# FFN, gated-delta, sparse-attention and short-convolution layers over 256 tokens

A Trainium2 kernel in Tile, and a series of changes to it. Each change is traced through the code, then its result is given.

The kernel runs a plan of transformer steps on 256 tokens and keeps the activations in the SBUF tile `x`. `Weights` streams weight pieces through four `raw` slots and splits all but the kept ones into a high and a low float32r part for the matmuls. In `gdn`, `Dense` issues one slice of a projection per step into `acc` banks and then pumps a list of generator tails that convolve, normalise, invert and gate the results. The tails share the `t2` slots and the `mid` PSUM banks; `lanes` also uses two DRAM tiles, `db` and `di`. Tracked dependences between tiles order the engines, and each tag's slots pass on in the order of first writes.

## The inputs

The reference program's inputs, by name, type and shape:

~~~text
x: float32 [1, 256, 1024]
positions: int32 [1, 256]
ffn_norm: float32 [4, 2, 1024]
ffn_w_gate_up: float32 [4, 2, 1024, 5632]
ffn_w_down: float32 [4, 2, 2816, 1024]
mixer_norm: float32 [4, 1024]
gdn_w_in: float32 [2, 1024, 4112]
gdn_conv_w: float32 [2, 4, 3072]
gdn_A_log: float32 [2, 8]
gdn_dt_bias: float32 [2, 8]
gdn_out_norm: float32 [2, 128]
gdn_w_out: float32 [2, 1024, 1024]
sc_w_in: float32 [1, 1024, 3072]
sc_conv_w: float32 [1, 3, 1024]
sc_w_out: float32 [1, 1024, 1024]
nsa_w_in: float32 [1, 1024, 2608]
nsa_q_norm: float32 [1, 64]
nsa_k_norm: float32 [1, 3, 64]
nsa_cmp_pe: float32 [1, 2, 32, 64]
nsa_cmp_w1: float32 [1, 2, 2048, 256]
nsa_cmp_b1: float32 [1, 2, 256]
nsa_cmp_w2: float32 [1, 2, 256, 64]
nsa_cmp_b2: float32 [1, 2, 64]
nsa_w_out: float32 [1, 1024, 1024]
~~~

## The kernel

This version passes the check below. Parts that the changes do not touch are left out, as marked.

~~~python
from contextlib import ExitStack
import concourse.bass as bass
import concourse.tile as tile
from concourse import mybir
from concourse._compat import with_exitstack
F32 = mybir.dt.float32
F32R = mybir.dt.float32r
BF16 = mybir.dt.bfloat16
I32 = mybir.dt.int32
AF = mybir.ActivationFunctionType
OP = mybir.AluOpType
AX = mybir.AxisListType
D = 1024
S = 256
DFF = 2816
KT = D // 128
FT = DFF // 128
EPS = 1e-6
ROPE_THETA = 10000.0
PI, TWO_PI = 3.1415925, 6.283185307179586
TWO_PI_PARTS = (6.28125, 0.0019350051879882812, 3.0199159819e-07)
ROUND = 12582912.0
GELU = 0.7978845608028654
GDN_ORDER = "k0 v0 k1 v1 g0 g1 q0 q1".split()
class Weights:
    ROOM, LOADS = 6, 4
    def __init__(self, tc, ctx):
        self.nc = tc.nc
        self.raw_pool = ctx.enter_context(tc.tile_pool(name="raw", bufs=self.LOADS))
        self.part_pool = ctx.enter_context(tc.tile_pool(name="parts", bufs=self.ROOM))
        self.srcs, self.halves, self.last, self.kept = [], [], {}, set()
        self.raw, self.parts = {}, {}
        self.loaded = self.high = self.low = self.retired = self.freed = 0
    def add(self, srcs, halves):
        first, piece = len(self.srcs), len(self.halves) // 2
        self.srcs += srcs
        for n, view in halves:
            self.last[first + n] = len(self.halves)
            self.halves.append((first + n, view))
        return list(range(piece, len(self.halves) // 2))
    def keep(self, srcs):
# ... lines 42 to 45 left out
    def plain(self, c):
        return self.raw[c]
# ... lines 48 to 51 left out
    def free(self):
        while self.freed < self.loaded and self.freed not in self.kept and self.last[self.freed] < self.low:
            self.freed += 1
        self.load()
    @staticmethod
    def view(t, dims):
# ... lines 58 to 60 left out
        names = "abc"[:len(dims)]
        return t[:, :n].rearrange(f"p ({' '.join(names)}) -> p {' '.join(names)}", **dict(zip(names, dims)))
    def load(self):
        while self.loaded < min(self.freed + self.LOADS, len(self.srcs)):
            src = self.srcs[self.loaded]
            raw = self.view(self.raw_pool.tile([128, 2048], F32, name="raw"), src.shape[1:])
            if len(src.shape) == 4:
                n = src.shape[3] // (1 if self.loaded else 2)
                for c in range(0, src.shape[3], n):
                    for b in range(src.shape[2]):
                        self.nc.sync.dma_start(raw[:, :, b, c:c + n], src[:, :, b, c:c + n])
            else:
                self.nc.sync.dma_start(raw, src)
            self.raw[self.loaded] = raw
            self.loaded += 1
# ... lines 76 to 78 left out
    def hi(self):
        g = self.high
        if g >= len(self.halves) or g >= self.retired + self.ROOM or self.halves[g][0] >= self.loaded:
            return
        raw = self.half(g)
        self.parts[g] = [self.view(self.part_pool.tile([128, 1024], F32R, name=x), raw.shape[1:])
# ... lines 85 to 87 left out
    def lo(self, engine=None):
        g = self.low
        if g >= self.high:
            return
        (engine or self.nc.vector).tensor_sub(self.parts[g][1], self.half(g), self.parts[g][0])
        self.low += 1
        self.free()
    def ahead(self, i, engine=None):
        while self.high < min(2 * i + 2, len(self.halves), self.retired + self.ROOM):
            before = self.high
            self.hi()
            self.lo(engine)
            if self.high == before:
                break
        while self.low < self.high:
            self.lo(engine)
    def use(self, i):
# ... lines 105 to 107 left out
    def retire(self, i):
        self.retired = 2 * i + 2
# ... lines 110 to 113 left out
def kernel_body(ctx, tc, plan, a, out):
    nc = tc.nc
    ctx.enter_context(tc.manual_schedule())
    const = ctx.enter_context(tc.tile_pool(name="const", bufs=1))
    big = ctx.enter_context(tc.tile_pool(name="big", bufs=1))
    work = ctx.enter_context(tc.tile_pool(name="work", bufs=2))
    psum = ctx.enter_context(tc.tile_pool(name="psum", bufs=1, space=bass.MemoryType.PSUM))
    W = Weights(tc, ctx)
    def bank(tag="acc"):
        return psum.tile([128, 512], F32, name=tag, tag=tag, bufs=4)
    def mid():
        return bank("mid")
    def b8(dt, name, shape=(KT, S)):
        return big.tile([128, *shape], dt, name=name, tag="b8", bufs=10)
    def t2(name, shape=(2, S), dt=F32):
        return work.tile([128, *shape], dt, name=name, tag="t2", bufs=8)
    def add_pairs(w):
        w = w.rearrange("(k p) (t n) -> p k t n", p=128, t=2)
        ids = []
        for c in range(0, w.shape[3], 256):
            ids += W.add([w[:, h:h + 4, :, c:c + 256] for h in (0, 4)],
                         [(h, lambda r, s=s: r[:, :, :, s * 128:(s + 1) * 128]) for s in range(2) for h in range(2)])
        return ids
    def add_rows(w, rows):
        w = w.rearrange("(k p) n -> p k n", p=128)
        ids = []
        for c in range(0, rows // 128, 2):
            ids += W.add([w[:, c:c + 2]], [(0, lambda r, s=s: r[:, s:s + 1]) for s in range(2)])
        return ids
    def add_cols(w, c0, n):
        w = w.rearrange("(k p) n -> p k n", p=128)
        ids = []
        for c in range(c0, c0 + n, 512):
            ids += W.add([w[:, h:h + 4, c:c + 512] for h in (0, 4)],
                         [(h, lambda r, s=s: r[:, :, s * 256:(s + 1) * 256]) for s in range(2) for h in range(2)])
        return ids
    def add_wide(w, c):
        w = w.rearrange("(k p) n -> p k n", p=128)
        return W.add([w[:, h:h + 4, c:c + 512] for h in (0, 4)],
                     [(h, lambda r, s=s: r[:, 2 * s:2 * s + 2]) for h in range(2) for s in range(2)])
    steps = []
    for kind, layer, i in plan:
        if kind == "ffn":
            steps.append((add_pairs(a["ffn_w_gate_up"][layer, i]), add_rows(a["ffn_w_down"][layer, i], DFF)))
        if kind == "gdn":
            w = a["gdn_w_in"][i]
            units = {}
            for u in GDN_ORDER:
                c = D * "qkvg".index(u[0]) + 512 * int(u[1])
                units[u] = (add_wide if u[0] == "g" else add_cols)(w, *([c] if u[0] == "g" else [c, 512]))
            steps.append((units, add_rows(a["gdn_w_out"][i], D)))
        if kind == "nsa":
            w = a["nsa_w_in"][i]
            w1 = a["nsa_cmp_w1"][i].rearrange("s (h m p) n -> s h p m n", h=2, p=128)
            steps.append((add_wide(w, 1536), add_wide(w, 2048), add_wide(w, 0), add_cols(w, 1024, 512),
                          add_wide(w, 512), W.keep([w1[0, 0], w1[0, 1]]), W.keep([w1[1, 0], w1[1, 1]]),
                          add_rows(a["nsa_w_out"][i], D)))
        if kind == "sc":
            w = a["sc_w_in"][i]
            steps.append((add_pairs(w[:, D:]), add_cols(w, 0, D), add_rows(a["sc_w_out"][i], D)))
    xin = b8(F32, "xin", (2, D))
    norm_rows = t2("norm_rows", (128,))[:96]
    nc.sync.dma_start(norm_rows[:64], a["ffn_norm"].rearrange("l i (k p) -> (l i k) p", p=128))
    nc.scalar.dma_start(norm_rows[64:], a["mixer_norm"].rearrange("l (k p) -> (l k) p", p=128))
    for c in range(0, D, 512):
        nc.sync.dma_start(xin[:, :, c:c + 512], a["x"][0, :, c:c + 512].rearrange("(t p) d -> p t d", p=128))
    W.load()
    ij = const.tile([128, 128], I32, name="ij")
    nc.gpsimd.iota(ij, pattern=[[1, 128]], base=0, channel_multiplier=-1)
    ident = const.tile([128, 128], F32, name="ident")
    nc.vector.tensor_scalar(ident, ij, 0.0, None, op0=OP.is_equal)
    ones = const.tile([128, 128], F32, name="ones")
    nc.vector.memset(ones, 1.0)
    neghalf = const.tile([128, 16], F32, name="neghalf")
# ... lines 188 to 192 left out
    x = const.tile([128, KT, S], F32, name="x")
# ... lines 194 to 196 left out
    norms = const.tile([128, 96], F32, name="norms")
# ... lines 198 to 200 left out
    def norm_start():
        n = Normed()
        n.hi, n.lo = b8(F32R, "xhi"), b8(F32R, "xlo")
        n.sq = b8(F32, "sq")
        return n
    def norm_hi(n, k, col, squares=True):
# ... lines 207 to 210 left out
    def norm_square(n, k):
        nc.scalar.activation(n.sq[:, k:k + 2], x[:, k:k + 2], AF.Square)
# ... lines 213 to 219 left out
    def norm_sums(n):
        p = bank()
        for t in range(2):
            nc.tensor.matmul(p[:, t:t + 1], n.sq[:, 0, t * 128:(t + 1) * 128], ones[:, :1], start=True, stop=True)
        n.r = work.tile([128, 2], F32, name="rcol")
        nc.vector.tensor_scalar(n.r, p[:, :2], 1.0 / D, EPS, op0=OP.mult, op1=OP.add)
        nc.gpsimd.tensor_tensor(n.r, n.r, neghalf[:, :2], op=OP.pow)
    def norm_rows(n):
# ... lines 228 to 233 left out
        n.rb = work.tile([128, S], F32, name="rb")
# ... lines 235 to 239 left out
    def pair(tag="acc"):
        return bank(tag).rearrange("p (s t) -> p s t", s=2)
    def rest(steps):
        while True:
            try:
                next(steps)
            except StopIteration as end:
                return end.value
    def output(k):
# ... lines 249 to 254 left out
        nc.vector.tensor_copy(o[:, 1], p[:, 1])
        nc.sync.dma_start(out[0, :, k * 128:(k + 2) * 128].rearrange("(t p) c -> p t c", p=128), o)
    def add_rows_steps(pieces, inputs, ktiles, scale, next_col, engine=None):
        outs = [pair("mid") for _ in range(4)]
        nn = None
        for q, j in enumerate(pieces):
            last = q == len(pieces) - 1
            W.use(j)
            if last:
                nn = norm_start()
            for kk, m in ([(kk, m) for m in range(0, KT, 2) for kk in range(2)] if last else
                          [(kk, m) for kk in range(2) for m in range(0, KT, 2)]):
                k = 2 * q + kk
# ... lines 268 to 297 left out
    def add_rows_out(*args):
        return rest(add_rows_steps(*args))
# ... lines 300 to 309 left out
    def two_cols(j, acc, ks, n):
        for k in ks:
# ... lines 312 to 314 left out
            for s in range(2):
                mm3(acc[:, s], (hi[:, s], lo[:, s]), (n.hi[:, k], n.lo[:, k]), k == 0 and s == 0, k == KT - 1)
    def dense(j, n):
        acc = pair()
        W.use(j)
# ... lines 320 to 322 left out
        return acc
    def two_first(pieces, n):
        accs = [dense(pieces[0], n), pair()]
        W.use(pieces[1])
# ... lines 327 to 337 left out
        return accs
    def ffn(pieces, n, next_col, loads):
        gu, dn = pieces
        hh, hl = [], []
# ... lines 342 to 369 left out
    sc_taps = const.tile([128, 24], F32, name="sc_taps")
# ... lines 371 to 376 left out
    def sc(pieces, n, next_col):
# ... lines 378 to 397 left out
        rb2 = work.tile([128, S], F32, name="rb2", bufs=1)
# ... lines 399 to 416 left out
    G = Gdn()
    dram = ctx.enter_context(tc.tile_pool(name="dram", bufs=1, space=bass.MemoryType.DRAM))
    def small(name, shape, dt=F32):
        return work.tile([128, *shape], dt, name=name, bufs=1)
    def gdn_masks():
# ... lines 422 to 430 left out
        def before(n, name):
            p, c, d = (ff[:, q] for q in range(3))
            m = const.tile([128, 128], F32, name=name)
# ... lines 434 to 439 left out
        G.half = const.tile([128, 4], F32, name="half")
# ... lines 441 to 443 left out
        G.odd = const.tile([128, 1], F32, name="oddlane")
        nc.vector.tensor_copy(G.odd, p[:, :1])
        G.tri = const.tile([128, 128], F32, name="tri")
        nc.vector.tensor_scalar(G.tri, ij, 0.0, None, op0=OP.is_ge)
        if not hasattr(G, "identb"):
            G.identb = const.tile([128, 128], BF16, name="identb")
            nc.vector.tensor_copy(G.identb, ident)
        G.neg = const.tile([128, 2, 128], BF16, name="trineg")
# ... lines 452 to 475 left out
    def gdn_decays(g, n):
        p = mid()[:16, :S]
        for k in range(KT):
            mm3(p, [v[:, k] for v in g.ab], (n.hi[:, k], n.lo[:, k]), k == 0, k == KT - 1)
        c = t2("abrows", (S,))[:16]
        nc.scalar.activation(c, p, AF.Copy)
        yield
        p = mid()[:, :32].rearrange("p (t c) -> p t c", t=2)
        for t in range(2):
            nc.tensor.transpose(p[:, t], c[:, t * 128:(t + 1) * 128], ident[:16, :16])
        rh = small("rh", (2,))
        nc.vector.tensor_scalar(rh, n.r, 0.5, None, op0=OP.mult)
        z, th = small("gz", (2, 8)), small("gth", (2, 8))
        for t in range(2):
            nc.vector.scalar_tensor_tensor(z[:, t], p[:, t, :8], n.r[:, t:t + 1], g.rows[:, 1],
                                           op0=OP.mult, op1=OP.add)
            nc.scalar.activation(th[:, t], p[:, t, 8:], AF.Tanh, scale=rh[:, t:t + 1])
        az, e = small("gaz", (2, 8)), small("ge", (2, 8))
        nc.vector.scalar_tensor_tensor(az, z, -1.0, z, op0=OP.mult, op1=OP.max)
        nc.scalar.activation(e, az, AF.Exp, scale=-1.0)
        eA = small("geA", (8,))
        nc.scalar.activation(eA, g.rows[:, 0], AF.Exp)
        nc.gpsimd.tensor_scalar(z, z, 0.0, None, op0=OP.max)
        yield
        g.beta = small("gbeta", (2, 8))
        nc.gpsimd.tensor_scalar(g.beta, th, 0.5, 0.5, op0=OP.mult, op1=OP.add)
        s, s2, q = small("gs", (2, 8)), small("gs2", (2, 8)), small("gq", (2, 8))
        nc.vector.tensor_scalar(q, e, 2.0, None, op0=OP.add)
        nc.vector.reciprocal(q, q)
        nc.vector.tensor_mul(s, e, q)
        nc.vector.tensor_mul(s2, s, s)
        nc.vector.tensor_scalar(q, s2, -2.0 / 15, None, op0=OP.mult)
        for d in (13, 11, 9, 7, 5, 3):
            nc.vector.scalar_tensor_tensor(q, q, -2.0 / d, s2, op0=OP.add, op1=OP.mult)
        nc.vector.scalar_tensor_tensor(q, q, -2.0, s, op0=OP.add, op1=OP.mult)
        nc.gpsimd.tensor_sub(q, q, z)
        g.g = small("gg", (2, 8))
        nc.gpsimd.tensor_mul(g.g, q, eA[:, None, :].to_broadcast([128, 2, 8]))
        yield
        p = mid()[:, :32].rearrange("p (x t h) -> p x t h", x=2, t=2)
        nc.tensor.matmul(p[:, 0], G.tri, g.g, start=True, stop=True)
        nc.tensor.matmul(p[:, 1], ones, g.g, start=True, stop=True)
        g.ngc, g.egc, g.ekd = small("ngc", (2, 8)), small("egc", (8,)), small("ekd", (8,))
        nc.vector.tensor_scalar(g.ngc, p[:, 0], -1.0, None, op0=OP.mult)
        nc.scalar.activation(g.egc, p[:, 0, 1], AF.Exp)
        nc.vector.tensor_add(g.ekd, p[:, 1, 0], g.ngc[:, 0])
        nc.scalar.activation(g.ekd, g.ekd, AF.Exp)
        yield
    def converted(k, engine=None, other=None):
# ... lines 525 to 528 left out
        if k == 6:
            W.lo(other)
    def tiles(j, n, engine=None, other=None):
        acc = pair()
        W.use(j)
        for k in range(KT):
            if k:
                yield
            two_cols(j, acc, [k], n)
            converted(k, engine, other)
        W.retire(j)
        return [acc]
    class Dense:
        def __init__(self, work):
            self.tails, self.done = [], 0
            self.steps, self.finished = self.run(work), False
        def run(self, work):
            for products, tail in work:
                acc = yield from products
                self.tails.append(tail(acc))
                yield
            self.finished = True
        def pump(self):
            self.tails = [t for t in self.tails if next(t, self) is not self]
        def fill(self, steps):
            for _ in range(steps):
                next(self.steps, None)
                self.done += 1
                self.pump()
        def until(self, step):
            self.fill(max(0, step - self.done))
        def meet(self, condition):
            while not condition():
                self.fill(1)
        def products(self):
            for _ in self.steps:
                self.done += 1
                self.pump()
    def l2(name, shape=(2, S), dt=F32):
        return work.tile([128, *shape], dt, name=name, tag="l2", bufs=5)
    def wait(steps):
        for _ in range(steps):
            yield
    LD = 10
    F1 = 2
    QW = 1
    VW = 0
    F2 = 3
    F3 = 3
    F4 = 3
    LK = 20
    LQ = 4
    LV = 12
    LM = 7
    LI = 3
    LS = 8
    LT = 5
    LP = 2
    LE = 0
    LF = 5
    C1 = 2
    C2 = 6
    C3 = 1
    def conv(t, taps, tiles, o):
        for s, m in enumerate(tiles):
            nc.scalar.activation(o[:, s], t[:, s], AF.Copy, scale=taps[:, 72 + m:73 + m])
        yield from wait(C1)
        for s, m in enumerate(tiles):
            for j in (1, 2, 3):
                c = (3 - j) * 24 + m
                nc.vector.scalar_tensor_tensor(o[:, s, j:], t[:, s, :S - j], taps[:, c:c + 1], o[:, s, j:],
                                               op0=OP.mult, op1=OP.add)
        yield from wait(C2)
    def four(tag="mid"):
        return bank(tag).rearrange("p (x c) -> p x c", x=4)
    def gdn(pieces, n, next_col, g):
        units, outs = pieces
        ss = small("ss", (2, 4, 2, 2))
        cq, n2, sv = small("gcq", (2, 4, 2)), small("n2", (2, 4, 2)), small("gsv", (2, 8))
        done, H = set(), []
        iv, ivt = b8(F32, "giv", (16, 128)), b8(F32, "givt", (16, 128))
        for half in range(2):
            h = Gdn()
            h.keys = h.roots = h.values = 0
            h.ga = b8(F32, "ga", (4, 2, 2, 128))
            k = b8(F32, "gk", (4, 4, 128))
            h.k2 = k[:, :2]
            h.kd, h.kE, h.qd = (k[:, q] for q in range(3))
            h.iv, h.ivt = iv[:, 8 * half:8 * half + 8], ivt[:, 8 * half:8 * half + 8]
            h.K, h.sv = [None, None], sv[:, half]
            h.gates = [k[:, 3]]
            H.append(h)
        def scaled(acc):
            while not hasattr(n, "rb"):
                yield
            t = t2("g_t")
            nc.vector.tensor_mul(t, acc, n.rb[:, None, :].to_broadcast([128, 2, S]))
            yield
            return t
        def two_heads():
            return mid().rearrange("p (x t c) -> p x t c", x=2, t=2)
        def turned(x):
            p = two_heads()
            for e in range(2):
                for t in range(2):
                    nc.tensor.transpose(p[:, e, t], x[:, e, t * 128:(t + 1) * 128], ident)
            return p
        def products(k, x):
            p = two_heads()
            for e in range(2):
                for t in range(2):
                    c = slice(t * 128, (t + 1) * 128)
                    nc.tensor.matmul(p[:, e, t], k[:, e, c], x[:, e, c], start=True, stop=True)
            return p
        def squares(p, f, e, s):
            junk = t2("g_junk", (128,))
            for x in range(2):
                for t in range(2):
                    nc.scalar.activation(junk, p[:, x, t], AF.Square, accum_out=ss[:, f, e + x, t, s:s + 1])
        def decayed(p):
# ... lines 649 to 659 left out
            for x in range(2):
                h = 2 * p + x
                for t in range(2):
                    nc.scalar.activation(f.ga[:, e + x, t, 0], pg[:, x, t], AF.Exp, bias=g.ngc[:, t, h:h + 1])
            done.add(("decays", p))
            yield
        def keys_in(p, acc):
            q, e = p // 2, 2 * (p % 2)
            f = H[q]
            t = yield from scaled(acc)
            k = f.K[p % 2] = l2("g_k")
            while "steps" not in done:
                yield
            yield from conv(t, g.taps, (8 + 2 * p, 9 + 2 * p), k)
# ... lines 674 to 676 left out
            yield from wait(LT)
            while ("decays", p) not in done:
                yield
            pk = turned(k)
# ... lines 681 to 688 left out
            yield from wait(LS)
            nc.gpsimd.tensor_tensor(f.sv[:, 2 * e:2 * e + 4], m, G.half[:, :4], op=OP.pow)
            f.roots += 2
            yield from wait(LK)
            for x in range(2):
                h = 2 * p + x
                nc.scalar.activation(f.kd[:, e + x], f.kd[:, e + x], AF.Copy, scale=g.ekd[:, h:h + 1])
                nc.scalar.activation(f.kE[:, e + x], f.kE[:, e + x], AF.Copy, scale=g.egc[:, h:h + 1])
        def queries_in(p, acc):
            q, e = p // 2, 2 * (p % 2)
            f = H[q]
            t = yield from scaled(acc)
            while QW and "lanes" not in done:
                yield
            o = t2("g_q")
            yield from conv(t, g.taps, (2 * p, 2 * p + 1), o)
            while ("decays", 3) not in done:
                yield
            nc.scalar.activation(o, o, AF.Silu)
            yield from wait(LQ)
            pk = turned(o)
            pa = products(f.K[p % 2], o)
            nc.gpsimd.tensor_mul(f.qd[:, e:e + 2], o[:, :, 128:], f.qd[:, e:e + 2])
            yield
            squares(pk, q, e, 0)
            nc.vector.tensor_mul(f.ga[:, e:e + 2, :, 0], pa, f.ga[:, e:e + 2, :, 0])
            done.add(("queries", p))
        def room(h):
            if not hasattr(h, "v"):
                w = b8(F32, "gv", (16, 128))
                h.v, h.S = w[:, :8], w[:, 8:12]
                h.gates.append(w[:, 12:])
        def values_in(p, acc):
            f, e = H[p // 2], 2 * (p % 2)
            t = yield from scaled(acc)
            while VW and "lanes" not in done:
                yield
            o = t2("g_vc")
            yield from conv(t, g.taps, (16 + 2 * p, 17 + 2 * p), o)
            while ("decays", 3) not in done or f.roots < e + 2:
                yield
            nc.scalar.activation(o, o, AF.Silu)
            yield from wait(LV)
            pv = turned(o)
            room(f)
            yield
            for x in range(2):
                for t in range(2):
                    c = 2 * (e + x) + t
                    nc.scalar.activation(f.v[:, c], pv[:, x, t], AF.Copy, scale=f.sv[:, c:c + 1])
            f.values += 1
        def gates_in(q, accs):
            h = H[q]
            while ("decays", 3) not in done:
                yield
            room(h)
            for t in range(2):
                nc.scalar.activation(h.gates[t], accs[t].rearrange("p (e c) -> p e c", e=4), AF.Silu,
                                     scale=n.r[:, t:t + 1])
                yield
            done.add(("gates", q))
        def lanes():
            db = dram.tile([4, 16, 32, 32], F32, name="db", bufs=2)
            di = dram.tile([2, 4, 16, 16, 32], F32, name="di", bufs=2)
            d, nD = small("gD", (2, 4, 2)), small("gnD", (2, 8))
            for q in range(2):
                h = H[q]
                while h.keys < 4:
                    yield
                nc.vector.reciprocal(d[:, q], n2[:, q])
                nc.vector.tensor_mul(d[:, q], d[:, q], g.beta[:, :, 4 * q:4 * q + 4].rearrange("p t h -> p h t"))
                h.D = d[:, q].rearrange("p h t -> p (h t)")
                nc.vector.tensor_scalar(nD[:, q], h.D, -1.0, None, op0=OP.mult)
                h.B = h.ga.rearrange("p h t s c -> p (h t) s c")[:, :, 1]
                nc.vector.tensor_mul(h.B, h.B, nD[:, q, :, None].to_broadcast([128, 8, 128]))
                yield from wait(2)
                for b in range(4):
                    r = slice(32 * b, 32 * b + 32)
                    (nc.sync if q else nc.scalar).dma_start(db[b, 8 * q:8 * q + 8].rearrange("m e c -> e m c"), h.B[r, :, r])
                if q == 0:
                    yield
            V, T = (H[1].ivt[:, 4 * x:4 * x + 4].rearrange("p x (y c) -> p (x y) c", c=32) for x in range(2))
            nc.gpsimd.iota(T.bitcast(I32), pattern=[[-2, 16], [1, 32]], base=0, channel_multiplier=0)
            nc.vector.tensor_copy(V, T.bitcast(I32))
            nc.vector.tensor_scalar(V, V, G.odd[:, :1], None, op0=OP.is_equal)
            yield from wait(4)
            M = H[0].ivt
            nc.gpsimd.memset(iv, 0.0)
            flat = db.rearrange("b m e c -> (b m) (e c)")
            for r in range(2):
                nc.scalar.dma_start(M[64 * r:64 * r + 64].rearrange("p x c -> p (x c)"), flat)
            yield from wait(LM)
            M = M.rearrange("p x (y c) -> p (x y) c", c=32)
            T = T.rearrange("p e c -> p (e c)")
            for k in range(31):
                e, c = k // 2 + 1, 31 - k
                if e == 1:
                    nc.vector.scalar_tensor_tensor(V[:, 0, k + 1:], M[:, k, k + 1:], V[:, 0, k:k + 1],
                                                   V[:, 0, k + 1:], op0=OP.mult, op1=OP.add)
                    continue
                t = T[:, :e * c].rearrange("p (e c) -> p e c", c=c)
                nc.vector.tensor_mul(t, M[:, k:k + 1, k + 1:].to_broadcast([128, e, c]),
                                     V[:, :e, k:k + 1].to_broadcast([128, e, c]))
                nc.vector.tensor_add(V[:, :e, k + 1:], V[:, :e, k + 1:], t)
                yield
            done.add("lanes")
            yield
            nc.scalar.dma_start(di.rearrange("r b m i c -> (r b m) i c"), V)
            yield from wait(LI)
            for b in range(4):
                for r in range(2):
                    (nc.sync if r else nc.scalar).dma_start(
                        iv[32 * b + r:32 * b + 32:2, :, 32 * b:32 * b + 32], di[r, b].rearrange("m i c -> i m c"))
            yield from wait(5)
            done.add("inverses")
        def merges(q, tag):
            h = H[q]
            iv, ivt = ([v[:, 4 * x:4 * x + 4] for x in range(2)] for v in (h.iv, h.ivt))
            B = [h.B[:, 4 * x:4 * x + 4] for x in range(2)]
            for x in range(2):
                p = four(tag)
                for y in range(4):
                    nc.tensor.transpose(p[:, y], iv[x][:, y], ident)
                nc.scalar.activation(ivt[x], p, AF.Copy)
            yield
            for n in (32, 64):
                r = 128 if n == 32 else 64
                mask = (G.m1 if n == 32 else G.m2).rearrange("p (a b c) -> p a b c", b=2, c=n)[:, None, :, 0]
                blocks = [[v.rearrange("p y (a b c) -> p y a b c", b=2, c=n)[:, :, :, z] for v in vs]
                          for z, vs in enumerate((ivt, iv))]
                def narrow():
                    p = bank(tag)[:, :256].rearrange("p (y c) -> p y c", y=4)
                    return p, p.rearrange("p y (a c) -> p y a c", c=n)
                pt = []
                for x in range(2):
                    p, pn = narrow()
                    for y in range(4):
                        nc.tensor.matmul(p[:, y], B[x][:, y], blocks[0][x][:, y], start=True, stop=True)
                    t = t2("g_pt", (4, r))
                    if n == 32:
                        nc.vector.memset(t, 0.0)
                        tn = t.rearrange("p y (a b c) -> p y a b c", b=2, c=n)[:, :, :, 0]
                    else:
                        tn = t.rearrange("p y (a c) -> p y a c", c=n)
                    nc.vector.tensor_mul(tn, pn, mask.to_broadcast([128, 4, 64 // n, n]))
                    pt.append((t, tn))
                yield
                for x in range(2):
                    p, pn = narrow()
                    for y in range(4):
                        nc.tensor.matmul(p[:r, y], pt[x][0][:, y], blocks[1][x][:, y], start=True, stop=True)
                    if n == 32:
                        p2, p2n = narrow()
                        for y in range(4):
                            nc.tensor.matmul(p2[:, y], iv[x][:, y], pt[x][1][:, y], start=True, stop=True)
                        nc.vector.tensor_add(blocks[0][x], blocks[0][x], p2n)
                    nc.vector.tensor_add(blocks[1][x][:r], blocks[1][x][:r], pn[:r])
                yield
        def scan(q, tag):
            h = H[q]
            D = h.D.rearrange("p (e t) -> p e t", t=2)
            v = h.v.rearrange("p (e t) c -> p e t c", t=2)
            iv, wT = h.iv, h.ivt[:, :4]
            def every(f):
                p = four(tag)
                for e in range(4):
                    f(e, p[:, e])
                return p
            p = every(lambda e, o: nc.tensor.matmul(o, iv[:, 2 * e], v[:, e, 0], start=True, stop=True))
            nc.vector.tensor_mul(v[:, :, 0], p, D[:, :, 0, None].to_broadcast([128, 4, 128]))
            p = every(lambda e, o: nc.tensor.matmul(o, h.kE[:, e], iv[:, 2 * e + 1], start=True, stop=True))
            nc.scalar.activation(wT, p, AF.Copy, scale=-1.0)
            yield
            p = every(lambda e, o: nc.tensor.matmul(o, h.kd[:, e], v[:, e, 0], start=True, stop=True))
            nc.scalar.activation(h.S, p, AF.Copy)
            h.o = [every(lambda e, o: nc.tensor.matmul(o, h.ga[:, e, 0, 0], v[:, e, 0], start=True, stop=True))]
            yield
            def new(e, o):
                nc.tensor.matmul(o, iv[:, 2 * e + 1], v[:, e, 1], start=True, stop=False)
                nc.tensor.matmul(o, wT[:, e], h.S[:, e], start=False, stop=True)
            p = every(new)
            nc.vector.tensor_mul(v[:, :, 1], p, D[:, :, 1, None].to_broadcast([128, 4, 128]))
            yield
            def out(e, o):
                nc.tensor.matmul(o, h.qd[:, e], h.S[:, e], start=True, stop=False)
                nc.tensor.matmul(o, h.ga[:, e, 1, 0], v[:, e, 1], start=False, stop=True)
            h.o.append(every(out))
            yield
        z = []
        def finish(q, t, tag):
# ... lines 879 to 883 left out
            o = t2("g_o", (4, 128))
            nc.vector.tensor_mul(o, h.o[t], h.gates[t])
            nc.vector.scalar_tensor_tensor(rf, rf, 1.0 / 128, cq[:, q, :, t], op0=OP.mult, op1=OP.add)
            nc.gpsimd.tensor_tensor(rf, rf, neghalf[:, :4], op=OP.pow)
            yield
            nc.vector.tensor_mul(o, o, rf[:, :, None].to_broadcast([128, 4, 128]))
            yield
            p = four(tag)
            for e in range(4):
                nc.tensor.transpose(p[:, e], o[:, e], ident)
            c = slice(t * 128, (t + 1) * 128)
            if not z:
                z.extend((b8(F32R, "gzh"), b8(F32R, "gzl")))
            zh, zl = (y[:, 4 * q:4 * q + 4, c] for y in z)
            nc.scalar.activation(zh, p, AF.Copy, scale=g.on)
            nc.vector.scalar_tensor_tensor(zl, p, g.on, zh, op0=OP.mult, op1=OP.subtract)
            yield
        work = []
        for u, ids in units.items():
            q = int(u[1])
            if u[0] == "g":
                work.append((wide(ids, n), lambda accs, q=q: gates_in(q, accs)))
            else:
                f = dict(q=queries_in, k=keys_in, v=values_in)[u[0]]
                work += [(tiles(ids[e], n), lambda acc, p=2 * q + e, f=f: f(p, acc[0])) for e in range(2)]
        dense = Dense(work)
        dense.fill(9)
        norm_sums(n)
        decays = gdn_decays(g, n)
        next(decays)
        norm_rows(n)
        def decay_steps():
            yield from wait(2)
            next(decays)
            yield
            next(decays)
            done.add("steps")
            yield from wait(LD)
            next(decays)
            for p in range(4):
                yield from wait(LE)
                for _ in decayed(p):
                    yield from wait(LF)
        dense.tails.append(decay_steps())
        dense.tails.append(lanes())
        dense.meet(lambda: "inverses" in done)
        both = [merges(q, "mid") for q in range(2)]
        for _ in both[0]:
            next(both[1], None)
            dense.fill(F1)
        dense.meet(lambda: {("queries", 0), ("queries", 1), ("gates", 0)} <= done and H[0].values == 2)
        def outputs(q, tag):
            nc.vector.tensor_scalar(cq[:, q], ss[:, q, :, :, 0], 128 * EPS, 128 * EPS * EPS, op0=OP.mult, op1=OP.add)
# ... lines 937 to 942 left out
        for _ in range(F2):
            next(first)
            dense.fill(F3)
        dense.products()
        dense.meet(lambda: not dense.tails)
        rows = add_rows_steps(outs, lambda k: (z[0][:, k], z[1][:, k]), KT, 1.0, next_col)
        for _ in first:
            next(second, None)
        early = iter(range(14))
        for _ in second:
            for _ in range(F4):
                if next(early, None) is not None:
                    next(rows)
        return rest(rows)
    def rows_of(dst, src):
        nc.gpsimd.dma_start(dst, bass.AP(tensor=src.tensor, offset=src.offset, ap=[[0, 128], [1, dst.shape[1]]]))
    def nsa_loads(g, i):
        w = t2("wg", (KT, 48))
# ... lines 961 to 984 left out
        if not hasattr(G, "identb"):
            G.identb = const.tile([128, 128], BF16, name="identb")
            nc.vector.tensor_copy(G.identb, ident)
        g.neg = const.tile([128, 128], BF16, name="nneg")
# ... lines 989 to 998 left out
        T = l2("nang", (8, 32 * 2))
# ... lines 1000 to 1027 left out
        nc.gpsimd.memset(g.vc, 0.0)
    def wide(js, n, engine=None):
        accs = [bank(), bank()]
        for q, j in enumerate(js):
            W.use(j)
            for kk in range(4):
                k = 4 * q + kk
                wh, wl = W.part(j, kk)
                for t in range(2):
                    if k or t:
                        yield
                    xh, xl = (v[:, k, t * 128:(t + 1) * 128] for v in (n.hi, n.lo))
                    nc.tensor.matmul(accs[t], xh, wh, start=k == 0, stop=False)
                    nc.tensor.matmul(accs[t], xh, wl, start=False, stop=False)
                    nc.tensor.matmul(accs[t], xl, wh, start=False, stop=k == KT - 1)
                    converted(2 * kk + t, engine)
            W.retire(j)
        return accs
    def nsa(pieces, n, next_col, g):
# ... lines 1047 to 1049 left out
        def mid():
            return bank(tag)
        def four():
            return mid().rearrange("p (x c) -> p x c", x=4)
        gates = small("ngates", (2, 16, 3))
        r2 = small("nr2", (2,))
        def gate_products():
# ... lines 1057 to 1061 left out
            return p
        def gates_in(acc):
            c = t2("gate_rows", (S,))[:48]
            nc.scalar.activation(c, acc, AF.Copy)
            rh = small("nrh", (2,))
            nc.vector.tensor_scalar(rh, n.r, 0.5, None, op0=OP.mult)
            yield from wait(2)
            p = mid()[:, :96].rearrange("p (t c) -> p t c", t=2)
            for t in range(2):
                nc.tensor.transpose(p[:, t], c[:, t * 128:(t + 1) * 128], ident[:48, :48])
            yield
            for t in range(2):
                nc.scalar.activation(gates[:, t], p[:, t].rearrange("p (h x) -> p h x", x=3), AF.Tanh,
                                     scale=rh[:, t:t + 1])
            yield
            nc.vector.tensor_scalar(gates, gates, 0.5, 0.5, op0=OP.mult, op1=OP.add)
            ready.add("gates")
        kv2 = b8(F32, "kv2", (2, 4, S))
        blk = [l2("blk", (8, 4, 15)) for _ in range(2)]
        def cc_in(s, acc):
# ... lines 1082 to 1089 left out
            nc.scalar.activation(kv2[64:, s, 1::2, :S - 1], ev[64:, :, 1:], AF.Copy)
            yield from wait(14 if s == 0 else 8)
            while s and "blk" not in ready:
                yield
# ... lines 1094 to 1194 left out
        def twice(x):
            return x[:, :, None, :].to_broadcast([128, 4, 2, 64])
        def branch_in(br, accs):
            for t in range(2):
                nc.scalar.activation(kv[:, t, br, :256], accs[t][:, :256], AF.Copy)
# ... lines 1200 to 1229 left out
        Q = {}
        def queries_in(b, accs):
            f = Q[b] = Gdn()
            f.qr = b8(F32R, "qr", (8, S))
            qs = b8(F32, "qs", (2048,))
            f.qs = qs[:, :1024].rearrange("p (g t) -> p g t", t=S)
            f.pc = qs[:, 1024:1536].rearrange("p (t g c) -> p t g c", t=2, g=2)
            for t in range(2):
                c = slice(t * 128, (t + 1) * 128)
                x = accs[t].rearrange("p (h d) -> p h d", d=64)
                sq = t2("qsq", (8, 64))
                nc.scalar.activation(sq, x, AF.Square)
                yield
                r = work.tile([128, 8], F32, name="nqr")
                nc.vector.tensor_reduce(r, sq, axis=AX.X, op=OP.add)
                yield from root(r, t, 0.125)
                q = t2("qs", (8, 64))
                nc.vector.tensor_mul(q, x, r[:, :, None].to_broadcast([128, 8, 64]))
                y, sn = rotate(q, g.rope[:, 0, 0, t, None, :], g.rope[:, 0, 1, t, None, :], [128, 8, 64])
                yield from wait(2)
                p = four()
                for h in range(4):
                    nc.tensor.transpose(p[:, h], q[:, 2 * h:2 * h + 2], ident)
                yield
                nc.scalar.activation(f.qs[:, :, c], p, AF.Copy)
                nc.vector.tensor_add(y, y, sn)
                yield from wait(0)
                d = [t2("qd", (4, 2, 64), F32R) for _ in range(2)]
                ym = [y[:, 4 * m:4 * m + 4] for m in range(2)]
                for m in range(2):
                    nc.scalar.activation(d[m][:, :, 0], ym[m], AF.Copy)
                yield from wait(0)
                for m in range(2):
                    nc.gpsimd.tensor_sub(d[m][:, :, 1], ym[m], d[m][:, :, 0])
                yield from wait(3)
                for m in range(2):
                    p = four()
                    for h in range(4):
                        nc.tensor.transpose(p[:, h], d[m][:, h].bitcast(F32), ident)
                    yield
                    nc.scalar.activation(f.qr[:, 4 * m:4 * m + 4, c], p, AF.Copy)
            ready.add(("queries", b))
            while ("compressed", 0) not in ready:
                yield
            yield from wait(0)
            yield from compressed_weights(b)
            ready.add(("pc", b))
        def compressed_weights(b):
# ... lines 1278 to 1287 left out
            m = work.tile([128, 2, 8], F32, name="ncm")
# ... lines 1289 to 1325 left out
        P, PT, PO = {}, {}, {}
        zero = small("zero", (1,), BF16)
        nc.vector.memset(zero, 0.0)
        def scores(h, t, x):
# ... lines 1330 to 1336 left out
            nm, sm = work.tile([128, 2], F32, name="nnm", bufs=4), work.tile([128, 2], F32, name="nsm", bufs=4)
# ... lines 1338 to 1347 left out
        def turned(h, t, x):
            e = P.pop((h, t, x))
            pt = bank("acc" if q > 10 else tag).rearrange("p (b k c) -> p b k c", b=2, k=2)
            for b in range(2):
                for k in range(t + 1):
                    nc.tensor.transpose(pt[:, b, k], e[:, b, k * 128:(k + 1) * 128], ident)
            o = PT[h, t, x] = t2("npt", (2, 2, 128))
            if x % 2:
                nc.vector.tensor_copy(o[:, :, :t + 1], pt[:, :, :t + 1])
            else:
                nc.scalar.activation(o[:, :, :t + 1], pt[:, :, :t + 1], AF.Copy)
# ... lines 1359 to 1444 left out
    def loads_of(kind, i):
        return gdn_loads(g, i) if kind == "gdn" else nsa_loads(g, i) if kind == "nsa" else iter(())
# ... lines 1447 to 1458 left out
PLAN = [("ffn", 0, 0), ("gdn", 0, 0), ("ffn", 0, 1),
# ... lines 1460 to 1462 left out
_INS = ["x", "positions", "ffn_norm", "ffn_w_gate_up", "ffn_w_down", "mixer_norm",
# ... lines 1464 to 1467 left out
_OUTS = [((1, 256, 1024), "float32")]
def build(inputs, plan=PLAN):
# ... lines 1470 to 1475 left out
    for name in _INS:
        a = _np.ascontiguousarray(inputs[name])
        arrays[f"in_{name}_dram"] = a
        args[name] = nc.dram_tensor(f"in_{name}_dram", a.shape, _mybir.dt.from_np(a.dtype),
                                    kind="ExternalInput").ap()
    outs = [nc.dram_tensor(f"out_{i}_dram", shape, _mybir.dt.from_np(_np.dtype(dtype)),
# ... lines 1482 to 1491 left out
~~~

## The check

Each version is built for the chip and then run in the instruction-level simulator with its race detector on. The run must end, and the outputs must be finite and agree with the reference within bounds. A version can fail by a data race (a PSUM bank conflict among them), a semaphore race, a deadlock, NaN or inf, wrong values, a read of memory that it has not written, or a refusal by the build. The simulator fills memory that was never written with NaN and refuses most reads of bytes that still belong to an earlier tile. Tile gives a tile its slot at its first write; tiles of one tag take their slots in the order in which the code first writes them, while other ready work may be reordered; a deadlock over slots is found when the kernel is built.

## Change 1, to the kernel above

~~~diff
--- before.py
+++ after.py
@@ -21,7 +21,7 @@
 TWO_PI_PARTS = (6.28125, 0.0019350051879882812, 3.0199159819e-07)
 ROUND = 12582912.0
 GELU = 0.7978845608028654
-GDN_ORDER = "k0 v0 k1 v1 g0 g1 q0 q1".split()
+GDN_ORDER = "k0 g0 k1 g1 v0 v1 q0 q1".split()
 class Weights:
     ROOM, LOADS = 6, 4
     def __init__(self, tc, ctx):
@@ -572,7 +572,7 @@
     LD = 10
     F1 = 2
     QW = 1
-    VW = 0
+    VW = 1
     F2 = 3
     F3 = 3
     F4 = 3
@@ -580,7 +580,6 @@
     LQ = 4
     LV = 12
     LM = 7
-    LI = 3
     LS = 8
     LT = 5
     LP = 2
@@ -749,7 +748,7 @@
             done.add(("gates", q))
         def lanes():
             db = dram.tile([4, 16, 32, 32], F32, name="db", bufs=2)
-            di = dram.tile([2, 4, 16, 16, 32], F32, name="di", bufs=2)
+            di = dram.tile([4, 16, 32, 32], F32, name="di", bufs=2)
             d, nD = small("gD", (2, 4, 2)), small("gnD", (2, 8))
             for q in range(2):
                 h = H[q]
@@ -764,7 +763,7 @@
                 yield from wait(2)
                 for b in range(4):
                     r = slice(32 * b, 32 * b + 32)
-                    (nc.sync if q else nc.scalar).dma_start(db[b, 8 * q:8 * q + 8].rearrange("m e c -> e m c"), h.B[r, :, r])
+                    nc.scalar.dma_start(db[b, 8 * q:8 * q + 8].rearrange("m e c -> e m c"), h.B[r, :, r])
                 if q == 0:
                     yield
             V, T = (H[1].ivt[:, 4 * x:4 * x + 4].rearrange("p x (y c) -> p (x y) c", c=32) for x in range(2))
@@ -793,12 +792,12 @@
                 yield
             done.add("lanes")
             yield
-            nc.scalar.dma_start(di.rearrange("r b m i c -> (r b m) i c"), V)
-            yield from wait(LI)
+            for r in range(2):
+                nc.scalar.dma_start(di.rearrange("b m (i r) c -> (b m) r i c", r=2)[:, r], V[64 * r:64 * r + 64])
+            yield from wait(4)
             for b in range(4):
-                for r in range(2):
-                    (nc.sync if r else nc.scalar).dma_start(
-                        iv[32 * b + r:32 * b + 32:2, :, 32 * b:32 * b + 32], di[r, b].rearrange("m i c -> i m c"))
+                r = slice(32 * b, 32 * b + 32)
+                nc.scalar.dma_start(iv[r, :, r], di[b].rearrange("m e c -> e m c"))
             yield from wait(5)
             done.add("inverses")
         def merges(q, tag):
~~~

The change reorders `GDN_ORDER` so gate units precede the values, sets `VW` to 1 so `values_in` waits for "lanes", stores `di` in row order, and puts these transfers on `nc.scalar`. Two things are to be checked: whether the `g_t` tiles held until "lanes" leave `t2` slots for every later first write, and whether `gates_in` frees its `acc` banks before later products need them.

Each unit takes 16 steps, so the `values_in` tails start at steps 72, 80, 88 and 96. `keys_in(3)` starts at 48 and waits at least 1 + 2 + 6 + 5 before `turned(k)`; `lanes` adds 2 + 4 + 7 + 29, so "lanes" is not done before step 104. All four values write `g_vc` in that step L and reach `turned(o)` at L + 20. "inverses" follows at L + 10, and `merges` writes its n = 32 `g_pt` tiles after L + 12. Four `g_vc`, a `g_q` and a query's `g_t` leave two of eight `t2` slots. The `g_pt` pair of q = 0 takes them; the `nc.vector.memset(t, 0.0)` of q = 1 waits.

All four `mid` banks are held: `pk` and `pa` of `queries_in(0)`, and both `narrow()` banks of q = 1, which need `g_pt`. `pk` needs a later `t2` tile, `g_junk`; the multiply of `pa` follows that memset on `nc.vector`. The held `g_pt`, `g_vc` and `g_q` need a `mid` bank, the `g_t` a new `g_q`. The circle closes.

`gates_in` reads only `accs[t]` and `n.r`; `acc` plays no part.

Verdict: it deadlocks.

Result: the version deadlocked.

~~~text
DeadlockException: Deadlock detected!
Tile raw_3934 (needed by I-3935, InstDMACopy from kernel.py::71) is waiting for a slot of tag 'raw' (without tag= or offset=, a tile's tag is its name) of pool 'raw' (bufs=4); all of that tag's slots are held by raw_3398, raw_3546, raw_3593, raw_3696.
Tile g_pt_3739 (needed by I-3740, InstMemset from kernel.py::828) is waiting for a slot of tag 't2' of pool 'work' (bufs=8); all of that tag's slots are held by g_pt_3723, g_pt_3731, g_q_3614, g_t_3716, g_vc_3524, g_vc_3527, g_vc_3530, g_vc_3533.
Tile mid_3776 (needed by I-3777, InstMatmult from kernel.py::838) is waiting for a slot of tag 'mid' (without tag= or offset=, a tile's tag is its name) of pool 'psum' (bufs=4); all of that tag's slots are held by mid_3705, mid_3710, mid_3734, mid_3742.
[cut]
~~~

## Change 2, to the kernel above

~~~diff
--- before.py
+++ after.py
@@ -21,7 +21,7 @@
 TWO_PI_PARTS = (6.28125, 0.0019350051879882812, 3.0199159819e-07)
 ROUND = 12582912.0
 GELU = 0.7978845608028654
-GDN_ORDER = "k0 v0 k1 v1 g0 g1 q0 q1".split()
+GDN_ORDER = "k0 v0 k1 g0 v1 g1 q0 q1".split()
 class Weights:
     ROOM, LOADS = 6, 4
     def __init__(self, tc, ctx):
@@ -580,7 +580,6 @@
     LQ = 4
     LV = 12
     LM = 7
-    LI = 3
     LS = 8
     LT = 5
     LP = 2
@@ -749,7 +748,7 @@
             done.add(("gates", q))
         def lanes():
             db = dram.tile([4, 16, 32, 32], F32, name="db", bufs=2)
-            di = dram.tile([2, 4, 16, 16, 32], F32, name="di", bufs=2)
+            di = dram.tile([4, 16, 32, 32], F32, name="di", bufs=2)
             d, nD = small("gD", (2, 4, 2)), small("gnD", (2, 8))
             for q in range(2):
                 h = H[q]
@@ -764,7 +763,7 @@
                 yield from wait(2)
                 for b in range(4):
                     r = slice(32 * b, 32 * b + 32)
-                    (nc.sync if q else nc.scalar).dma_start(db[b, 8 * q:8 * q + 8].rearrange("m e c -> e m c"), h.B[r, :, r])
+                    nc.scalar.dma_start(db[b, 8 * q:8 * q + 8].rearrange("m e c -> e m c"), h.B[r, :, r])
                 if q == 0:
                     yield
             V, T = (H[1].ivt[:, 4 * x:4 * x + 4].rearrange("p x (y c) -> p (x y) c", c=32) for x in range(2))
@@ -793,12 +792,12 @@
                 yield
             done.add("lanes")
             yield
-            nc.scalar.dma_start(di.rearrange("r b m i c -> (r b m) i c"), V)
-            yield from wait(LI)
+            for r in range(2):
+                nc.scalar.dma_start(di.rearrange("b m (i r) c -> (b m) r i c", r=2)[:, r], V[64 * r:64 * r + 64])
+            yield from wait(4)
             for b in range(4):
-                for r in range(2):
-                    (nc.sync if r else nc.scalar).dma_start(
-                        iv[32 * b + r:32 * b + 32:2, :, 32 * b:32 * b + 32], di[r, b].rearrange("m i c -> i m c"))
+                r = slice(32 * b, 32 * b + 32)
+                nc.scalar.dma_start(iv[r, :, r], di[b].rearrange("m e c -> e m c"))
             yield from wait(5)
             done.add("inverses")
         def merges(q, tag):
~~~

The change moves `g0` ahead of `v1` in `GDN_ORDER`, stores `di` in row order, and issues the `db`, `di` and `iv` transfers on `nc.scalar` alone. Two things are to be checked: whether every row of `V` reaches its own row of `iv` through `di` after both stores land, and whether the `acc` banks held by `gates_in` until `("decays", 3)` are freed before later products need them.

Lane 64r + 16b + m of `V` holds 16 rows; its row i is matrix row 2i + r. The store `di.rearrange("b m (i r) c -> (b m) r i c", r=2)[:, r]` puts it at row 2i + r of block (b, m), and two stores of 32768 elements cover the 65536 of `di` once. `iv[r, :, r]` takes row e of `di[b]` to partition 32b + e, as `32 * b + r` with step 2 did. The Trainium skill's DMA page says that a queue does not order two DMAs and a completion semaphore does. Each read of `di[b]` overlaps both stores to one tracked tile, so it waits for both.

`acc` has four banks, and `scaled` reads a `tiles` bank in the step that starts its tail, once `n.rb` is set. `g0` (steps 49-64) and a `v1` tile hold three, `g0` with `g1` (81-96) four. `q0` asks for a fifth at step 97, where the kernel above does too, and `decay_steps` counts pumps that `GDN_ORDER` does not move. The gate activations read only `accs[t]` and `n.r`, so they free the banks.

Verdict: it passes the check.

Result: the version passed the check.

## Change 3, on top of change 2

~~~diff
--- before.py
+++ after.py
@@ -21,7 +21,7 @@
 TWO_PI_PARTS = (6.28125, 0.0019350051879882812, 3.0199159819e-07)
 ROUND = 12582912.0
 GELU = 0.7978845608028654
-GDN_ORDER = "k0 v0 k1 g0 v1 g1 q0 q1".split()
+GDN_ORDER = "k0 g0 k1 g1 v0 v1 q0 q1".split()
 class Weights:
     ROOM, LOADS = 6, 4
     def __init__(self, tc, ctx):
~~~

The change reorders `GDN_ORDER` so that both gate units are computed before either value unit, with `VW` left at 0. Two things are to be checked: whether the `acc` banks that `gates_in` holds until `("decays", 3)` are released in time for the products behind them, and whether the `g_t`, `g_vc` and `g_q` tiles of the now adjacent values and queries can all obtain `t2` slots.

`acc` has four banks. `g0` takes two at steps 17-32, each `k1` tile one until `scaled` reads it, and `g1` two at 49-64, so `v0` asks for a fifth at step 65. The two activations of `gates_in` read `accs[t]` and `n.r` and write `k[:, 3]` and `gv`. Before `finish`, `gdn` writes eight `b8` tiles beside `xhi` and `xlo`, ten for ten slots. `decay_steps`, first pumped at step 10, sets `("decays", 3)` at 10 + 2 + 1 + 10 + 7 · 5 = 58, before step 65. Nothing the activations need comes from a later `acc` product, so the banks come free.

With `VW` = 0 a value tail writes `g_vc` one step after its start and transposes it 2 + 6 + 12 = 20 steps later. Tails start at 72, 80, 88 and 96, so three `g_vc` at most are live, and the last is transposed at 117. From 104 to 117 two queries add a `g_t` and a `g_q` each to at most two `g_vc`: six of eight slots. `lanes` ends no earlier than 48 + 14 + 1 + 42 = 105, and `g_pt` comes after 12 more steps, with no `g_vc` left. Four `g_pt` leave four slots for query tiles, whose steps the reorder does not move.

Verdict: it passes the check.

Result: the version passed the check.

## Change 4, on top of change 2

~~~diff
--- before.py
+++ after.py
@@ -21,7 +21,7 @@
 TWO_PI_PARTS = (6.28125, 0.0019350051879882812, 3.0199159819e-07)
 ROUND = 12582912.0
 GELU = 0.7978845608028654
-GDN_ORDER = "k0 v0 k1 g0 v1 g1 q0 q1".split()
+GDN_ORDER = "k0 v0 k1 v1 g0 g1 q0 q1".split()
 class Weights:
     ROOM, LOADS = 6, 4
     def __init__(self, tc, ctx):
@@ -572,7 +572,7 @@
     LD = 10
     F1 = 2
     QW = 1
-    VW = 0
+    VW = 1
     F2 = 3
     F3 = 3
     F4 = 3
~~~

The change restores the order with both value units before the gates and sets `VW` to 1, so `values_in` holds each scaled tile until "lanes" is done. Two things are to be checked: whether the waiting `g_t` tiles leave `t2` slots for the first writes of `g_vc` and `g_q`, and whether the `mid` banks suffice when the four `values_in` tails resume together.

`values_in` tails start at steps 24, 32, 56 and 64, and `queries_in(0)` at 104; `keys_in(3)` (48 + 17, seen by `lanes` one step later) and 42 waits of `lanes` put "lanes" at 108, later than the first check of each. At that step L five `g_t`, four `g_vc` and a `g_q` want eight `t2` slots. The ninth waits only for `conv` to finish reading a `g_t`, which takes no new slot, so this clears.

The four `g_vc` reach `turned(o)` at L + 2 + 6 + 12 and need `mid` banks there. "inverses" is done at L + 10, and `merges` writes its n = 32 tiles after L + 12. Four `g_vc`, a `g_q` and the next query's `g_t` hold six slots, the `g_pt` pair of q = 0 two; the `nc.vector.memset(t, 0.0)` of q = 1 waits. `pk` and `pa` of `queries_in(0)` and two `narrow()` banks of q = 1 fill `mid`. The `narrow()` banks need `g_pt`, `pk` needs a later `g_junk`, and the multiply of `pa` follows that memset on `nc.vector`. The held `g_pt`, `g_vc` and `g_q` need `mid`, the `g_t` a new `g_q`. Nothing moves.

Verdict: it deadlocks.

Result: the version deadlocked.

~~~text
DeadlockException: Deadlock detected!
Tile raw_3934 (needed by I-3935, InstDMACopy from kernel.py::71) is waiting for a slot of tag 'raw' (without tag= or offset=, a tile's tag is its name) of pool 'raw' (bufs=4); all of that tag's slots are held by raw_3400, raw_3546, raw_3593, raw_3696.
Tile g_pt_3739 (needed by I-3740, InstMemset from kernel.py::828) is waiting for a slot of tag 't2' of pool 'work' (bufs=8); all of that tag's slots are held by g_pt_3723, g_pt_3731, g_q_3614, g_t_3716, g_vc_3524, g_vc_3527, g_vc_3530, g_vc_3533.
Tile mid_3776 (needed by I-3777, InstMatmult from kernel.py::838) is waiting for a slot of tag 'mid' (without tag= or offset=, a tile's tag is its name) of pool 'psum' (bufs=4); all of that tag's slots are held by mid_3705, mid_3710, mid_3734, mid_3742.
[cut]
~~~
